# A change to a kernel

A Trainium2 kernel in raw Bass. Each change is traced through the code before it is run; then its result is given, and at the end why.

## The inputs

From the reference program:

~~~python
D_MODEL = 1024
BATCH = 1
SEQ = 512
DEPTH = 1
DEC_BATCH = 8
DEC_SEQ = 1
PAST_LEN = 4096
PAGE_SIZE = 128
D_A = D_MODEL
D_B = D_MODEL
N_MEM = 256
N_XHEADS = 4
D_XHEAD = D_MODEL // N_XHEADS
D_X = N_XHEADS * D_XHEAD
N_BRANCH = 3
K_A = 3
K_B = 31
D_FF = -(-8 * D_MODEL // (3 * 256)) * 256
SPLIT_SIZES = (D_A, D_A, D_A, D_B, D_B, D_X, N_BRANCH * D_MODEL)
D_IN = sum(SPLIT_SIZES)
EPS = 1e-6
kernel_name = "gated_branch_conv_xattn_decoder_step"
_drawn_inputs = setup_inputs
def setup_inputs(seed: int = 0) -> dict:
    key = jax.random.key(seed)
    ks = jax.random.split(key, 32)
    f32 = jnp.float32
    def nrm(k, shape, scale):
        return jax.random.normal(k, shape, f32) * scale
    def gain(k, shape):
        return 1.0 + 0.05 * jax.random.normal(k, shape, f32)
    L = DEPTH
    return {
        "x_prompt": nrm(ks[0], (BATCH, SEQ, D_MODEL), 1.0),
        "x_sample": nrm(ks[1], (DEC_BATCH, DEC_SEQ, D_MODEL), 1.0),
        "mem_prompt": nrm(ks[2], (BATCH, N_MEM, D_MODEL), 1.0),
        "cache_mem_k": nrm(ks[3], (L, DEC_BATCH, N_MEM, N_XHEADS, D_XHEAD), 1.0),
        "cache_mem_v": nrm(ks[4], (L, DEC_BATCH, N_MEM, N_XHEADS, D_XHEAD), 1.0),
        "state_conv_a": nrm(ks[5], (L, DEC_BATCH, K_A - 1, D_A), 1.0),
        "state_conv_b": nrm(ks[6], (L, DEC_BATCH, K_B - 1, D_B), 1.0),
        "norm_mix": gain(ks[7], (L, D_MODEL)),
        "w_in": nrm(ks[8], (L, D_MODEL, D_IN), D_MODEL ** -0.5),
        "b_gate": nrm(ks[9], (L, N_BRANCH * D_MODEL), 0.1),
        "conv_a_w": nrm(ks[10], (L, K_A, D_A), K_A ** -0.5),
        "w_out_a": nrm(ks[11], (L, D_A, D_MODEL), D_A ** -0.5),
        "conv_b_w": nrm(ks[12], (L, K_B, D_B), K_B ** -0.5),
        "conv_b_bias": nrm(ks[13], (L, D_B), 0.1),
        "ln_b_g": gain(ks[14], (L, D_B)),
        "ln_b_b": nrm(ks[15], (L, D_B), 0.1),
        "w_out_b": nrm(ks[16], (L, D_B, D_MODEL), D_B ** -0.5),
        "norm_mem": gain(ks[17], (L, D_MODEL)),
        "w_k": nrm(ks[18], (L, D_MODEL, N_XHEADS, D_XHEAD), D_MODEL ** -0.5),
        "w_v": nrm(ks[19], (L, D_MODEL, N_XHEADS, D_XHEAD), D_MODEL ** -0.5),
        "w_out_x": nrm(ks[20], (L, D_X, D_MODEL), D_X ** -0.5),
        "w_o": nrm(ks[21], (L, D_MODEL, D_MODEL), D_MODEL ** -0.5),
        "norm_ffn": gain(ks[22], (L, D_MODEL)),
        "w_ff_gate": nrm(ks[23], (L, D_MODEL, D_FF), D_MODEL ** -0.5),
        "w_ff_up": nrm(ks[24], (L, D_MODEL, D_FF), D_MODEL ** -0.5),
        "w_ff_down": nrm(ks[25], (L, D_FF, D_MODEL), D_FF ** -0.5),
        "norm_final": gain(ks[26], (D_MODEL,)),
    }
def setup_inputs(seed=0):
    import zlib
    import numpy as np
    out = dict(_drawn_inputs(seed))
    spreads = {}
    factors = {'ln_b_g': 3.178}
    for name, (base, spread) in spreads.items():
        noise = np.random.default_rng([zlib.crc32(name.encode()), seed]).standard_normal(out[name].shape)
        drawn = base * np.exp(spread * noise) if base else spread * noise
        out[name] = __import__('jax').numpy.asarray(drawn.astype(out[name].dtype))
    for name, factor in factors.items():
        out[name] = (out[name] * factor).astype(out[name].dtype)
    return out
~~~

## The kernel

This version passes the check below. Parts that the changes do not touch are left out, as marked.

~~~python
from contextlib import ExitStack
import numpy as np
import concourse.bass as bass
from concourse import mybir
P = 128
D = 1024
KT = D // P
TP, TS = 512, 8
TOK = TP + TS
HALF = TOK // 2
N_MEM, NH, DH = 256, 4, 256
K_A, K_B = 3, 31
D_FF = 2816
FT = D_FF // P
CW = 256
HK = KT // 2
EPS = 1e-6
BATCHES = ((0, 2), (2, 4), (4, 7))
# ... lines 19 to 24 stand in the diff
    0, 1, 2, 5, 8, 39, 40, 41, 42, 43)
C_KV, C_B, C_Q, C_CX, C_X, C_BA, C_A, C_GB, C_OB, C_WO, C_F, C_D, C_END = (
    0, 8, 16, 20, 28, 36, 40, 48, 52, 56, 60, 82, 94)
def number_uses():
    T, n = {}, 0
    def use(name, count=1):
        nonlocal n
        T[name] = n
        n += count
# ... lines 34 to 41 left out
    for h in range(NH):
# ... lines 43 to 45 left out
        use(f"q{h}1")
        if h == 0:
# ... lines 48 to 65 stand in the diff
    use("a", 16)
    use("gb", 10)
# ... lines 68 to 76 left out
def decoder_step(nc, x_prompt, x_sample, mem_prompt, cache_mem_k, cache_mem_v, state_conv_a,
# ... lines 78 to 82 left out
    ALU, ACT, AX = mybir.AluOpType, mybir.ActivationFunctionType, mybir.AxisListType
    T = number_uses()
    def chunks(w):
        return w.rearrange("(k p) n -> p k n", p=P)
    win = chunks(w_in[0])
    wk = chunks(w_k[0].rearrange("d h e -> d (h e)"))
# ... lines 89 to 101 stand in the diff
    def align(off):
        return -(-off // 32) * 32
    def at(name, shape, dt, off):
        size = 4 * int(np.prod(shape[1:]))
        used[name] = off + size
        return nc.alloc_sbuf_tensor_at(name, shape, dt, offset=base + off)
# ... lines 108 to 110 left out
    ACTV = KT * TOK
# ... lines 112 to 114 left out
    o_mg = align(o_ub + 4 * (KT + 1) * SLOT)
    o_h = o_mg + 4 * ACTV
# ... lines 117 to 124 left out
    xn = [part(b, 0) for b in (big_h, big_l)]
    br = [part(b, 1) for b in (big_h, big_l)]
# ... lines 127 to 132 left out
    o_p2h, o_p2l = o_bh + 8 * ACTV, o_bl + 8 * ACTV
# ... lines 134 to 140 left out
    ubyb = at("ubyb", [P, KT + 1, SLOT], f32, o_ub)
    merged = at("merged", [P, KT, TOK], f32, o_mg)
    yA = at("yA", [P, KT, TOK], f32, o_h)
    sgB = at("sgB", [P, KT, TOK], f32, o_h)
    h_sb = at("h_sb", [P, KT, TOK], f32, o_h)
    stage = [at(f"stage{n}", [P, D], f32, o_ub + 4 * D * n if n < 8 else o_h + 4 * D * (n - 6))
             for n in range(10)]
    prow = at("prow", [R_ALL, D], f32, o_h)
# ... lines 149 to 157 stand in the diff
    ys_st = at("ys_st", [TS, D], f32, o_ub + 16 * D)
    gfin = at("gfin", [P, D], f32, o_ub + 20 * D)
    junk = at("junk", [P, D], f32, o_ub + 24 * D)
    o = o_sm
    sg = at("sg", [P, 2, SG], f32, o)
    p_f = at("p_f", [P, 4, N_MEM], f32, o)
# ... lines 164 to 170 stand in the diff
    prm = at("prm", [P, KT, R_ALL], f32, o)
    o += 4 * KT * R_ALL
    ysb = at("ysb", [P, KT, TS], f32, o)
    o += 4 * KT * TS
    ysa = at("ysa", [P, KT, TS], f32, o)
    o += 4 * KT * TS
    ua_tail = at("ua_tail", [P, KT, TS + 2], f32, o)
# ... lines 178 to 188 stand in the diff
    o += 32
    st = at("st", [P, 64], f32, o)
    o += 256
    ss, rs_, mx, nb, rsum, rrec = (st[:, a:b] for a, b in ((0, 8), (8, 16), (16, 20), (20, 24), (24, 28), (28, 32)))
    mx32, nb32, rsum32, rrec32 = (st[0:NH * TS, 32 + n:33 + n] for n in range(4))
    ssy, rfin, t_ = st[:, 36:51], st[:, 51:56], st[:, 56:64]
    assert base + o <= nc.sbuf_usable_end, (base + o, nc.sbuf_usable_end)
    junk_norm = at("junk_norm", [P, D], f32, o_bh + 4 * (ACTV + KT * N_MEM))
    def flat(t):
        return t[:, :, :].rearrange("p a b -> p (a b)")
    prm_f, ubyb_f, merged_f, yA_f = flat(prm), flat(ubyb), flat(merged), flat(yA)
    def param(tile, row):
        if isinstance(tile, int):
            return prm[:, tile, row:row + 1]
        return prm_f[:, bass.ds(tile * R_ALL + row, 1)]
    ctx = ExitStack()
    with ctx:
        acc = [ctx.enter_context(nc.psum_tensor(f"acc{n}", [P, 2, 512], f32)) for n in range(4)]
        def sem(name):
            return ctx.enter_context(nc.semaphore(name))
        acc_done = sem("acc_done")
        acc_read = sem("acc_read")
# ... lines 211 to 218 left out
        ident_made = sem("ident_made")
# ... lines 220 to 236 left out
        at_hi = sem("at_hi")
        at_exp = sem("at_exp")
        at_max = sem("at_max")
        at_step = sem("at_step")
# ... lines 241 to 246 stand in the diff
        cv_step = sem("cv_step")
        cs_step = sem("cs_step")
        c_copied = sem("c_copied")
        u_used = sem("u_used")
        ca_step = sem("ca_step")
        v_hi = sem("v_hi")
# ... lines 253 to 256 left out
        a_sig = sem("a_sig")
        a_step = sem("a_step")
        gb_sig = sem("gb_sig")
        ln_step = sem("ln_step")
# ... lines 261 to 289 left out
        def halves(use):
            return acc[use % 4][:, :, 0:HALF]
# ... lines 292 to 297 left out
        def two(ap):
            return ap.rearrange("p (h t) -> p h t", h=2)
        def f(ap):
            return ap.bitcast(f32)
        @block.sync
        def _(sp):
# ... lines 304 to 359 left out
            sp.wait_ge(stored, 16 * 2)
            for s in range(2):
                sp.wait_ge(kv_stored[s], 16 * 4)
            sp.wait_ge(ubo_stored, 32)
            sp.wait_ge(uao_stored, 32)
            sp.wait_ge(y_out, 16 * 5)
        @block.gpsimd
        def _(pool):
            nc.gpsimd.memset(ident[:, :], 0.0).then_inc(ident_made, 1)
            nc.gpsimd.memset(ones[:, 0:4], 1.0 / D).then_inc(const_made, 1)
            nc.gpsimd.memset(ones[:, 4:8], EPS).then_inc(const_made, 1)
            nc.gpsimd.memset(st[:, :], 1.0).then_inc(stats_clear, 1)
# ... lines 372 to 379 stand in the diff
                    pool.wait_ge(w_hi, 2 * c + s + 1)
                    nc.gpsimd.tensor_tensor(w_l[:, c % 2, ks, :], w_raw[:, c % 2, ks, :], f(w_h[:, c % 2, ks, :]),
                                            ALU.subtract).then_inc(kv_w_lo, 1)
            for c in range(C_B, C_END):
                pool.wait_ge(w_neg, c - C_B + 1)
                pool.dma_start(w_l[:, c % 2, :, :].rearrange("p k n -> p (k n)"),
                               w_raw[:, c % 2, :, :].rearrange("p k n -> p (k n)"),
                               accum_op=ALU.add).then_inc(w_rest[c % 2], 16)
        @block.scalar
        def _(act):
            def done(use):
                act.wait_ge(acc_done, use + 1)
            def hi_part(slot, negative=True):
                for s in range(2):
                    ks = slice(s * HK, (s + 1) * HK)
                    nc.scalar.activation(w_h[:, slot, ks, :], w_raw[:, slot, ks, :], ACT.Copy).then_inc(w_hi, 1)
# ... lines 396 to 398 left out
            def split(c, slot, last_use=None):
                act.wait_ge(w_loaded[slot], (c // 2 + 1) * 16)
                if last_use is not None:
                    done(last_use)
                hi_part(slot, c >= C_B)
# ... lines 404 to 468 left out
            def probs_t(h):
                use = T[f"pt{h}"]
                done(use)
                nc.scalar.activation(pt_hl[0][:, :, :], acc[use % 4][:, :, :], ACT.Copy).then_inc(at_hi, 1)
            def out_t(h):
                use = T[f"o{h}"]
                done(use)
                nc.scalar.activation(br[0][:, 2 * h:2 * h + 2, 0:TP], acc[use % 4][:, :, :], ACT.Copy) \
                    .then_inc(at_hi, 1)
            for s in range(2):
                act.wait_ge(kv_stored[s], 16 * 4)
            def q_part(h, j):
# ... lines 481 to 484 left out
                nc.scalar.activation(two(q_hl[0][:, j, :]), halves(use), ACT.Copy).then_inc(q_hi, 1)
            for h in range(NH):
                split(C_Q + h + 1, (h + 1) % 2, T["b"] + 15 if h == 0 else T[f"q{h - 1}1"])
# ... lines 488 to 491 left out
                if h == 0:
                    act.wait_ge(acc_read, T["btail"] + 1)
                    act.dma_start(conv_b_prompt[0, 0], ubo[0:PAD, :]).then_inc(ubo_stored, 16)
# ... lines 495 to 505 stand in the diff
                if h == 0:
                    act.wait_ge(ubo_stored, 32)
                act.wait_ge(at_max, h + 1)
                for t in range(4):
                    nc.scalar.activation(p_f[:, t, :], acc[use % 4][:, t // 2, (t % 2) * N_MEM:(t % 2 + 1) * N_MEM],
# ... lines 511 to 555 stand in the diff
                        u0 = i * 8 + (t0 + 4 * p)
                        split_in_loop(i, 4, c0, 2 * p + 1, u0 - 1)
                        for j in range(2):
                            done(u0 + j)
                            act.wait_ge(acc_read, u0)
                            nc.scalar.activation(two(sg[:, j, 2:SG]), halves(t0 + 4 * p + j), ACT.Sigmoid,
                                                 bias=param(i * 4 + (2 * p + j), row)).then_inc(sig, 1)
                        split_in_loop(i, 4, c0, 2 * p + 2, u0 + 1)
            act.wait_ge(u_used, 1 + KT)
            gate_stage(T["x"], C_X, R_BG + BR_X, x_sig)
            for n in range(KT):
# ... lines 567 to 569 left out
                nc.scalar.activation(br[0][:, n, :], yA[:, n, :], ACT.Copy).then_inc(ba_hi, 1)
# ... lines 571 to 697 left out
        def _(dve):
            V = nc.vector
            def done(use):
                dve.wait_ge(acc_done, use + 1)
# ... lines 702 to 734 left out
            V.tensor_copy(prm[:, :, :], blocks(T["param"], R_ALL)).then_inc(acc_read, 1)
# ... lines 736 to 800 left out
            def conv(tile, steps):
                y = ubyb_f[:, bass.ds(tile * SLOT, TP)]
                for k in steps:
                    if not isinstance(tile, int) or tile or k:
                        dve.wait_ge(cv_step, tile * K_B + min(k, K_B))
                    if k == K_B:
                        V.scalar_tensor_tensor(
                            ubyb_f[:, bass.ds(tile * SLOT + TP, TS)], ubyb_f[:, bass.ds(tile * SLOT + (SLOT + PAD + TP), TS)],
                            param(tile, R_CB + K_B - 1), flat(ysb)[:, bass.ds(tile * TS, TS)], ALU.mult, ALU.add) \
                            .then_inc(cs_step, 1)
                        continue
                    u = ubyb_f[:, bass.ds(tile * SLOT + (SLOT + k), TP)]
                    w = param(tile, R_CB + k)
                    if k == 0:
                        ins = V.tensor_scalar(y, u, w, param(tile, R_CBIAS), ALU.mult, ALU.add)
                    else:
                        ins = V.scalar_tensor_tensor(y, u, w, y, ALU.mult, ALU.add)
                    ins.then_inc(cv_step, 1)
# ... lines 819 to 821 left out
            for i in range(2):
                for p in range(2):
# ... lines 824 to 834 left out
                    for j in range(2):
                        n = 4 * i + 2 * p + j
                        done(u0 + 2 + j)
                        V.tensor_tensor(two(ubyb[:, n + 1, PAD:SLOT]), halves(u0 + 2 + j), two(sg[:, j, 2:SG]),
                                        ALU.mult).then_inc(acc_read, 1 if j else 3)
# ... lines 840 to 842 left out
            def lo_part(use, dst, src, release=1):
                nonlocal hi_count
                hi_count += 1
                done(use)
                dve.wait_ge(at_hi, hi_count)
                ins = V.tensor_tensor(dst[1], src, f(dst[0]), ALU.subtract)
                if release:
                    ins.then_inc(acc_read, release)
            def q_lo(h, j):
                use = T[f"q{h}{j}"]
                done(use)
                dve.wait_ge(q_hi, 2 * h + j + 1)
                V.tensor_copy(qs_f[:, j, :], acc[use % 4][:, 1, HALF - TS:HALF])
                V.tensor_tensor(two(q_hl[1][:, j, :]), halves(use), two(f(q_hl[0][:, j, :])),
                                ALU.subtract).then_inc(acc_read, 1)
            def probs_lo(h, release=1):
                use = T[f"pt{h}"]
                lo_part(use, [q[:, :, :] for q in pt_hl], acc[use % 4][:, :, :], release)
# ... lines 861 to 878 stand in the diff
                scores = acc[use % 4][:, :, :].rearrange("p b (t m) -> p (b t) m", m=N_MEM)
                V.reduce_max(mx[:, :], scores, AX.X).then_inc(at_step, 1)
                dve.wait_ge(at_step, 2 * h + 1)
                V.tensor_scalar(nb[:, :], mx[:, :], -(DH ** -0.5), None, ALU.mult).then_inc(at_max, 1)
            def normalise(h, release):
                dve.wait_ge(at_exp, 4 * h + 4)
                V.reciprocal(rrec[:, :], rsum[:, :]).then_inc(at_step, 1)
                dve.wait_ge(at_step, 2 * h + 2)
                V.tensor_tensor(p_f[:, :, :], p_f[:, :, :],
                                rrec[:, :].rearrange("p (t m) -> p t m", m=1).broadcast_to([P, 4, N_MEM]),
                                ALU.mult).then_inc(acc_read, release)
            taps = (0, 14, 20, 25, 25)
            for h in range(NH):
# ... lines 892 to 894 left out
                if h:
                    probs_lo(h - 1)
                conv(2, range(taps[h], taps[h + 1]) if h else range(3, 8))
                q_lo(h, 1)
                if h == 0:
# ... lines 900 to 902 left out
                    conv(0, [K_B])
# ... lines 904 to 976 stand in the diff
                        dst = merged_f[:, bass.ds(i * (4 * TOK) + (2 * p + j) * TOK, TOK)]
# ... lines 978 to 984 stand in the diff
            dve.wait_ge(u_used, 1 + KT)
            for n in range(KT):
                done(T["ba"] + n)
                V.tensor_tensor(two(yA[:, n, :]), halves(T["ba"] + n), two(yA[:, n, :]), ALU.mult) \
# ... lines 989 to 1017 stand in the diff
                V.memset(mx[:, n // 2:n // 2 + 1], 0.0).then_inc(acc_read, 2)
            done(gb)
            for k in range(KT):
                ins = V.tensor_tensor(two(ubyb[:, k, 0:TOK]), two(ubyb[:, k, 0:TOK]), halves(gb), ALU.subtract)
                ins.then_inc(ln_sub, 1)
            dve.wait_ge(ln_sq, 1)
            V.tensor_copy(total, sg[:, 0, 0:TOK]).then_inc(acc_read, 1)
            dve.wait_ge(acc_read, gb + 1)
            for k in range(1, KT):
                dve.wait_ge(ln_sq, k + 1)
                V.tensor_tensor(total, total, sg[:, k % 2, 0:TOK], ALU.add).then_inc(ln_acc, 1)
# ... lines 1029 to 1033 left out
            V.reciprocal(sg[:, 1, 0:TOK], sg[:, 1, 0:TOK]).then_inc(acc_read, 1)
            dve.wait_ge(acc_read, gb + 6)
            def affine(k):
                V.scalar_tensor_tensor(ubyb[:, k, 0:TOK], ubyb[:, k, 0:TOK], param(k, R_LNG), sg[:, 1, 0:TOK],
                                       ALU.mult, ALU.mult).then_inc(z_aff, 1)
# ... lines 1039 to 1139 left out
        def _(pe):
            M = nc.tensor
            def free(use):
                if not isinstance(use, int) or use >= 4:
                    pe.wait_ge(acc_read, use - 3)
            def flip(out, src):
                rows = src.shape[0]
                return M.transpose(out, src, ident[0:rows, 0:rows])
# ... lines 1148 to 1172 left out
            def tile_lo(slot, j, use, x, k_at=0, ks=KT, stop=True, loaded=None):
# ... lines 1174 to 1177 left out
                for k in range(ks):
                    for b in range(2):
                        last = M.matmul(out[:, b, 0:HALF], w_l[:, slot, k, cols],
# ... lines 1181 to 1183 left out
            def tile(slot, j, use, x, c=None, beside=None):
                tile_hi(slot, j, use, x, first_half=c if c is None else (lambda s: 2 * c + s + 1), beside=beside)
                return tile_lo(slot, j, use, x, loaded=c)
            def chunk(c, slot, use, static, x, ready=None):
                def halves_of(s):
                    if isinstance(c, int):
                        return c * 2 + (s + 1)
                    return c[0] * (2 * c[1]) + (2 * c[2] + s + 1)
                for j in range(2):
                    free(use + j)
                    tile_hi(slot, j, static + j, x, ready=None if j else ready,
# ... lines 1195 to 1201 stand in the diff
                pe.wait_ge(row_scaled, n + 1)
                flip8(T["mem"] + n, stage[n], P)
            for c in range(8):
                use = T[f"kv{c}"]
                free(use)
# ... lines 1207 to 1223 left out
                last.then_inc(acc_done, 1)
# ... lines 1225 to 1248 left out
            def q_tile(h, j):
                use = T[f"q{h}{j}"]
                free(use)
                tile(h % 2, j, use, xn, c=None if j else C_Q + h).then_inc(acc_done, 1)
            def probs_t(h):
                use = T[f"pt{h}"]
                free(use)
                pe.wait_ge(acc_read, T[f"s{h}"] + 1)
                for t in range(4):
# ... lines 1258 to 1272 stand in the diff
                free(use)
                if h == 0:
                    pe.wait_ge(kv_lo, 4)
                pe.wait_ge(acc_read, T[f"pt{h}"] + 1)
                for e in range(2):
                    for m in range(2):
                        cols = slice(h * DH + e * P, h * DH + (e + 1) * P)
                        for n, (v, p) in enumerate(((0, 0), (0, 1), (1, 0))):
                            last = M.matmul(acc[use % 4][:, e, :], vM[v][:, m, cols], pt_hl[p][:, m, :],
                                            start=m == 0 and n == 0, stop=m == 1 and n == 2)
                last.then_inc(acc_done, 1)
            for h in range(NH):
# ... lines 1285 to 1288 left out
                if h == 0:
                    use = T["btail"]
                    free(use)
                    pe.wait_ge(acc_read, T["b"] + 16)
# ... lines 1293 to 1306 stand in the diff
                    for e in range(2):
                        for n, (q, k) in enumerate(((0, 0), (0, 1), (1, 0))):
                            last = M.matmul(acc[use % 4][:, t // 2, (t % 2) * N_MEM:(t % 2 + 1) * N_MEM],
                                            q_hl[q][:, e, t * P:(t + 1) * P], kT[k][:, 2 * h + e, :],
                                            start=e == 0 and n == 0, stop=e == 1 and n == 2)
# ... lines 1312 to 1364 stand in the diff
            use = T["ctail"]
            free(use)
            pe.wait_ge(u_used, 1 + KT)
            flip8_back(use, lambda k: ua_tail[:, k, :], slice(0, TS + 2), TS + 2)
            pairs(T["a"], C_A, (xn, br), (ba_lo, KT))
            def mean(use, src):
                free(use)
                for b in range(2):
                    last = M.matmul(acc[use % 4][:, b, 0:HALF], ones[:, 0:1].broadcast_to([P, P]),
                                    src[:, b * HALF:(b + 1) * HALF], start=True, stop=True)
                last.then_inc(acc_done, 1)
# ... lines 1376 to 1382 stand in the diff
            mean(gb + 5, ubyb[:, KT, :])
            chunk(C_GB + 2, 0, gb + 6, gb + 6, xn)
            chunk(C_GB + 3, 1, gb + 8, gb + 8, xn)
            for j in range(4):
                chunk(C_OB + j, j % 2, T["ob"] + 2 * j, T["ob"] + 2 * j, zb, None if j else (z_lo, 0))
# ... lines 1388 to 1471 left out
~~~

## The check

Each version is built for the chip and then run in the instruction-level simulator with its race detector on. The run must end, and the outputs must be finite and agree with the reference within bounds. A version can fail by a data race, a semaphore race, a deadlock, NaN or inf, wrong values, a read of memory that it has not written, or a refusal by the build. The simulator fills memory that was never written with NaN and refuses most reads of bytes that still belong to an earlier tile.

## Change 1, to the kernel above

~~~diff
--- before.py
+++ after.py
@@ -19,6 +19,7 @@
 PAD = K_B - 1
 SLOT = PAD + TOK
 SG = 2 + TOK
+MA = 16
 COL_AB, COL_AC, COL_AX, COL_BV, COL_BG, COL_Q, COL_GATE = (n * D for n in range(7))
 BR_A, BR_B, BR_X = range(3)
 (R_MEM, R_MIX, R_BG, R_CA, R_CB, R_CBIAS, R_LNG, R_LNB, R_FFN, R_ALL) = (
@@ -48,18 +49,17 @@
             use("btail")
         if h:
             use(f"o{h - 1}")
-            use(f"qb{h - 1}0")
-            use(f"qb{h - 1}1")
-        use(f"qt{h}")
+        use(f"qr{h}")
         use(f"s{h}")
     use("c0")
-    use("qb30")
     use("pt3")
     use("c1")
-    use("qb31")
     use("o3")
-    use("cx", 24)
-    T["ss"], T["sp"] = T["cx"], T["cx"] + 1
+    for q in range(1, 8):
+        use(f"cx{q}", 2)
+        if q in (3, 5, 7):
+            use(f"so{(q - 3) // 2}")
+    use("so3")
     use("x", 16)
     use("ba", 8)
     use("ctail")
@@ -89,13 +89,15 @@
     wv = chunks(w_v[0].rearrange("d h e -> d (h e)"))
     woa, wob, wox, wo = (chunks(w[0]) for w in (w_out_a, w_out_b, w_out_x, w_o))
     wfg, wfu, wfd = (chunks(w[0]) for w in (w_ff_gate, w_ff_up, w_ff_down))
-    kcache, vcache = (c[0].rearrange("s m h e -> (s m) (h e)").rearrange("(a p) c -> p a c", p=P)
+    kcache, vcache = (c[0].rearrange("s m h e -> (s m) (h e)").rearrange("(p a) c -> p a c", a=MA)
                       for c in (cache_mem_k, cache_mem_v))
     kout, vout = (o[0, 0].rearrange("m h e -> m (h e)").rearrange("(t p) c -> p t c", p=P)
                   for o in (mem_k_out, mem_v_out))
     xs_dram = x_sample.rearrange("s t d -> (s t) d")
     sa_dram = state_conv_a[0].rearrange("s j d -> (s j) d")
     sb_dram = state_conv_b[0].rearrange("s j d -> (s j) d")
+    sc_dram = nc.dram_tensor("sc_scratch", [NH, P, MA], f32).ap()
+    p_dram = nc.dram_tensor("p_scratch", [NH, P, MA], f32).ap()
     SB_ROWS = TS * PAD // 2
     base = -(-nc.sbuf_base // 32) * 32
     used = {}
@@ -149,9 +151,10 @@
     kv_f = at("kv_f", [P, 2, 2, CW], f32, o_h + 4 * D)
     q_hl = [at(f"q_{n}", [P, 2, TOK], f32r, o_h + 8 * TOK * i) for i, n in enumerate("hl")]
     pt_hl = [at(f"pt_{n}", [P, 2, TP], f32r, o_h + 16 * TOK + 8 * TP * i) for i, n in enumerate("hl")]
-    p32 = at("p32", [NH * TS, N_MEM], f32, o_h)
-    k_st = at("k_st", [P, 2 * TS, DH], f32, o_mg)
-    v_st = at("v_st", [P, 2, TS, DH], f32, o_mg)
+    k_st = at("k_st", [P, MA, DH], f32, o_mg)
+    v_st = [at("v_st0", [P, MA, DH], f32, o_mg), at("v_st1", [P, MA, DH], f32, o_p2h)]
+    o_acc = at("o_acc", [P, 2, 2, DH], f32, o_p2l)
+    ln_sum = at("ln_sum", [P, TOK], f32, o_p2l)
     uao = at("uao", [TS + 2, D], f32, o_p2h)
     hg = [at(f"hg_{n}", [P, KT, TOK], f32r, o_ub + 4 * ACTV * i) for i, n in enumerate("hl")]
     y_st = at("y_st", [P, 4, D], f32, o_ub)
@@ -164,7 +167,8 @@
     nrm_t = at("nrm_t", [P, KT, P], f32, o)
     ubo = at("ubo", [PAD + TS, D], f32, o)
     o = align(o + 8 * SG)
-    qs_hl = [at(f"qs_{n}", [TS, DH], f32r, o + 4 * DH * i) for i, n in enumerate("hl")]
+    qrep = at("qrep", [P, 2, DH], f32, o)
+    p32 = at("p32", [NH * TS, N_MEM], f32, o)
     o += 8 * DH
     ident = at("ident", [P, P], f32, o)
     o += 4 * P
@@ -178,11 +182,11 @@
     o += 4 * KT * (TS + 2)
     qs_f = at("qs_f", [P, 2, TS], f32, o)
     o += 64
-    sc = at("sc", [P, 2, NH * TS], f32, o)
+    sc = at("sc", [P, NH, MA], f32, o)
     o += 256
-    pT = at("pT", [P, 2, NH * TS], f32, o)
+    pT = at("pT", [P, NH, MA], f32, o)
     o += 256
-    ident_r = at("ident_r", [TS, TS], f32r, o)
+    sel = at("sel", [P, TS], f32, o)
     o += 32
     ones = at("ones", [P, 8], f32, o)
     eps = ones[:, 4:5]
@@ -241,6 +245,12 @@
         k_loaded = [sem("k_loaded0"), sem("k_loaded1")]
         v_loaded = [sem("v_loaded0"), sem("v_loaded1")]
         k_used = sem("k_used")
+        sel_made = sem("sel_made")
+        sc_out = sem("sc_out")
+        sc_rows = sem("sc_rows")
+        p_out = sem("p_out")
+        p_cols = sem("p_cols")
+        v_step = sem("v_step")
         ss_max = sem("ss_max")
         ss_exp = sem("ss_exp")
         ss_step = sem("ss_step")
@@ -372,8 +382,13 @@
             pool.wait_ge(ident_made, 1)
             nc.gpsimd.affine_select(out=ident[:, :], in_=ident[:, :], compare_op=ALU.not_equal, fill=1.0,
                                     base=0, pattern=[[-1, P]], channel_multiplier=1).then_inc(ident_made, 1)
-            pool.wait_ge(ident_made, 2)
-            nc.gpsimd.tensor_copy(ident_r[:, :], ident[0:TS, 0:TS]).then_inc(ident_made, 1)
+            nc.gpsimd.memset(sel[:, :], 1.0).then_inc(sel_made, 1)
+            pool.wait_ge(sel_made, 1)
+            nc.gpsimd.affine_select(out=sel[:, :], in_=sel[:, :], compare_op=ALU.is_ge, fill=0.0, base=0,
+                                    pattern=[[-MA, TS]], channel_multiplier=1).then_inc(sel_made, 1)
+            pool.wait_ge(sel_made, 2)
+            nc.gpsimd.affine_select(out=sel[:, :], in_=sel[:, :], compare_op=ALU.is_ge, fill=0.0, base=MA - 1,
+                                    pattern=[[MA, TS]], channel_multiplier=-1).then_inc(sel_made, 1)
             for c in range(C_B):
                 for s in range(2):
                     ks = slice(s * HK, (s + 1) * HK)
@@ -495,11 +510,8 @@
                     act.dma_start(conv_b_sample[0, :, PAD - 1, :], ubo[PAD:PAD + TS, :]).then_inc(ubo_stored, 16)
                 if h:
                     out_t(h - 1)
-                use = T[f"qt{h}"]
-                done(use)
-                nc.scalar.activation(qs_hl[0][:, :], acc[use % 4][0:TS, 0, 0:DH], ACT.Copy).then_inc(at_hi, 1)
                 if h:
-                    act.wait_ge(acc_read, T[f"qb{h - 1}0"] + 1)
+                    act.wait_ge(k_used, 2 * h - 1)
                     load_k(h, 0)
                 use = T[f"s{h}"]
                 done(use)
@@ -511,45 +523,53 @@
                                          ACT.Exp, bias=nb[:, t:t + 1], scale=DH ** -0.5,
                                          accum_out=rsum[:, t:t + 1]).then_inc(at_exp, 1)
                 if h:
-                    act.wait_ge(acc_read, T[f"qb{h - 1}1"] + 1)
+                    act.wait_ge(k_used, 2 * h)
                     load_k(h, 1)
-            def load_v(q):
-                h, n = divmod(q, 2)
-                act.dma_start(v_st[:, n, :, :], vcache[:, n * TS:(n + 1) * TS, h * DH:(h + 1) * DH]) \
-                    .then_inc(v_loaded[n], 16)
+            def load_v(h):
+                for n in range(2):
+                    act.dma_start(v_st[h % 2][:, n * TS:(n + 1) * TS, :],
+                                  vcache[:, n * TS:(n + 1) * TS, h * DH:(h + 1) * DH]).then_inc(v_loaded[h % 2], 16)
             def c_copy(n, use):
                 done(use)
                 nc.scalar.activation(two(sg[:, n, 2:SG]), halves(use), ACT.Copy).then_inc(c_copied, 1)
+            def sample_out(h):
+                use = T[f"so{h}"]
+                done(use)
+                nc.scalar.activation(br[0][:, 2 * h:2 * h + 2, TP:TOK],
+                                     acc[use % 4][:, 0, 0:2 * TS].rearrange("p (e s) -> p e s", e=2),
+                                     ACT.Copy).then_inc(v_hi, 1)
             split(C_CX + 1, 1, T["q31"])
             probs_t(3)
             c_copy(0, T["c0"])
-            act.wait_ge(k_used, 1)
-            load_v(0)
             c_copy(1, T["c1"])
             out_t(3)
-            use = T["ss"]
-            done(use)
+            load_v(1)
+            act.wait_ge(k_used, 8)
+            act.dma_start(sc_dram.rearrange("h p a -> p h a"), sc[:, :, :]).then_inc(sc_out, 16)
+            load_v(0)
+            split(C_CX + 2, 0, T["c1"])
+            act.wait_ge(sc_out, 16)
+            act.dma_start(p32[:, :], sc_dram.rearrange("h (s q) a -> (h s) (q a)", q=MA)).then_inc(sc_rows, 16)
             act.wait_ge(ss_max, 1)
-            nc.scalar.activation(p32[:, :], acc[use % 4][0:NH * TS, 0, 0:N_MEM], ACT.Exp, bias=nb32,
-                                 scale=DH ** -0.5, accum_out=rsum32).then_inc(ss_exp, 1)
-            act.wait_ge(acc_read, T["qb31"] + 1)
-            load_v(1)
-            for q in range(8):
-                u0 = T["cx"] + 3 * q
-                if q:
-                    split(C_CX + q + 1, (q + 1) % 2, u0 - 2 if q > 1 else T["c1"])
-                if q and q % 2 == 0:
+            nc.scalar.activation(p32[:, :], p32[:, :], ACT.Exp, bias=nb32, scale=DH ** -0.5,
+                                 accum_out=rsum32).then_inc(ss_exp, 1)
+            act.wait_ge(ss_step, 3)
+            act.dma_start(p_dram.rearrange("h (s q) a -> (h s) (q a)", q=MA), p32[:, :]).then_inc(p_out, 16)
+            for q in range(2, 8):
+                split(C_CX + q + 1, (q + 1) % 2, T[f"cx{q - 1}"] + 1)
+                if q == 2:
+                    act.wait_ge(p_out, 16)
+                    act.dma_start(pT[:, :, :], p_dram.rearrange("h p a -> p h a")).then_inc(p_cols, 16)
+                if q % 2 == 0:
+                    if q >= 4:
+                        act.wait_ge(v_step, MA * (q // 2 - 1))
+                        load_v(q // 2)
+                        sample_out(q // 2 - 2)
                     act.wait_ge(u_used, q + 1)
                     for n in range(2):
-                        c_copy(n, u0 + n)
-                use = u0 + 2
-                done(use)
-                h, n = divmod(q, 2)
-                nc.scalar.activation(br[0][:, 2 * h:2 * h + 2, TP + 4 * n:TP + 4 * n + 4],
-                                     acc[use % 4][:, 0, 0:8].rearrange("p (e s) -> p e s", e=2),
-                                     ACT.Copy).then_inc(v_hi, 1)
-                if q + 2 < 8:
-                    load_v(q + 2)
+                        c_copy(n, T[f"cx{q}"] + n)
+            for h in (2, 3):
+                sample_out(h)
             def gate_stage(t0, c0, row, sig):
                 with act.Fori(0, 2) as i:
                     for p in range(2):
@@ -861,18 +881,17 @@
             def out_lo(h, release=1):
                 use = T[f"o{h}"]
                 lo_part(use, [b[:, 2 * h:2 * h + 2, 0:TP] for b in br], acc[use % 4][:, :, :], release)
+            def query_rows(h):
+                use = T[f"qr{h}"]
+                done(use)
+                V.tensor_copy(qrep[:, h % 2, :], acc[use % 4][:, 0, 0:DH]).then_inc(acc_read, 1)
             def sample_scores(h, u):
                 dve.wait_ge(k_loaded[u], 16 * (h + 1))
-                use = T[f"qb{h}{u}"]
-                done(use)
-                for s in range(4):
-                    for m in range(2):
-                        a = (4 * u + s) * 2 + m
-                        col = (4 * u + s) * NH + h
-                        ins = V.scalar_tensor_tensor(
-                            k_st[:, a, :], k_st[:, a, :], 1.0, acc[use % 4][:, s // 2, (s % 2) * DH:(s % 2 + 1) * DH],
-                            ALU.mult, ALU.mult, accum_out=sc[:, m, col:col + 1])
-                return ins
+                dve.wait_ge(acc_read, T[f"qr{h}"] + 1)
+                for a in range(u * TS, (u + 1) * TS):
+                    ins = V.scalar_tensor_tensor(k_st[:, a, :], k_st[:, a, :], 1.0, qrep[:, h % 2, :],
+                                                 ALU.mult, ALU.mult, accum_out=sc[:, h, a:a + 1])
+                ins.then_inc(k_used, 1)
             def score_max(h):
                 use = T[f"s{h}"]
                 done(use)
@@ -904,73 +923,91 @@
                     conv(1, [K_B])
                 if h:
                     out_lo(h - 1)
-                    sample_scores(h - 1, 0).then_inc(acc_read, 1)
-                use = T[f"qt{h}"]
-                lo_part(use, [q[:, :] for q in qs_hl], acc[use % 4][0:TS, 0, 0:DH], 0)
+                    sample_scores(h - 1, 0)
+                query_rows(h)
                 score_max(h)
                 if h:
-                    sample_scores(h - 1, 1).then_inc(acc_read, 1)
+                    sample_scores(h - 1, 1)
                 else:
                     conv(2, range(8, 11))
-                normalise(h, 2)
+                normalise(h, 1)
                 if h == 0:
                     conv(2, range(11, taps[1]))
-            sample_scores(3, 0).then_inc(k_used, 1)
+            sample_scores(3, 0)
             dve.wait_ge(c_copied, 1)
-            probs_lo(3, 3)
+            probs_lo(3, 2)
+            sample_scores(3, 1)
             dve.wait_ge(c_copied, 2)
-            sample_scores(3, 1).then_inc(acc_read, 2)
-            use = T["ss"]
-            done(use)
-            V.reduce_max(mx32, acc[use % 4][0:NH * TS, 0, 0:N_MEM], AX.X).then_inc(ss_step, 1)
+            out_lo(3, 2)
+            V.memset(sg[:, :, 0:2], 0.0).then_inc(u_used, 1)
+            conv(2, range(taps[NH], CV))
+            dve.wait_ge(sc_rows, 16)
+            V.reduce_max(mx32, p32[:, :], AX.X).then_inc(ss_step, 1)
             dve.wait_ge(ss_step, 1)
             V.tensor_scalar(nb32, mx32, -(DH ** -0.5), None, ALU.mult).then_inc(ss_max, 1)
-            out_lo(3)
+            conv(3, range(0, 3))
             dve.wait_ge(ss_exp, 1)
             V.reciprocal(rrec32, rsum32).then_inc(ss_step, 1)
             dve.wait_ge(ss_step, 2)
             V.tensor_scalar(p32[:, :], p32[:, :], rrec32, None, ALU.mult).then_inc(ss_step, 1)
-            use = T["sp"]
-            done(use)
-            V.tensor_copy(pT[:, :, :], acc[use % 4][:, 0, 0:2 * NH * TS].rearrange("p (m c) -> p m c", m=2)) \
-                .then_inc(ss_step, 1)
-            V.memset(sg[:, :, 0:2], 0.0).then_inc(u_used, 1)
-            conv(2, range(taps[NH], CV))
-            with dve.Fori(0, 2) as i:
-                for p in range(2):
-                    u0 = i * 12 + (T["cx"] + 6 * p)
-                    def piece(n, use, static, release):
-                        done(use)
-                        dve.wait_ge(v_hi, i * 4 + (2 * p + n + 1))
-                        cols = slice(TP + 4 * n, TP + 4 * n + 4)
-                        h2 = bass.ds(i * 4 + 2 * p, 2)
-                        V.tensor_tensor(br[1][:, h2, cols], acc[static % 4][:, 0, 0:8].rearrange("p (e s) -> p e s", e=2),
-                                        f(br[0][:, h2, cols]), ALU.subtract).then_inc(acc_read, release)
-                    dve.wait_ge(c_copied, i * 4 + (2 * p + 2))
-                    piece(0, u0 + 2, T["cx"] + 6 * p + 2, 3)
-                    conv(i + 3, Q4[2 * p][:6])
-                    for j in range(2):
-                        n = i * 4 + (2 * p + j)
-                        done(u0 + (3 + j))
-                        V.tensor_tensor(two(sg[:, j, 2:SG]), halves(T["cx"] + 6 * p + 3 + j), two(sg[:, j, 2:SG]),
-                                        ALU.mult).then_inc(acc_read, 1)
-                        dve.wait_ge(acc_read, u0 + (4 + j))
-                        if j:
-                            piece(1, u0 + 5, T["cx"] + 6 * p + 5, 1)
-                        y = yA_f[:, bass.ds(n * TOK, TP)]
-                        V.tensor_scalar(y, sg[:, j, 0:TP], param(n, R_CA), None, ALU.mult).then_inc(ca_step, 1)
-                        V.scalar_tensor_tensor(yA_f[:, bass.ds(n * TOK + TP, TS)], sg[:, j, SG - TS:SG],
-                                               param(n, R_CA + 2), flat(ysa)[:, bass.ds(n * TS, TS)], ALU.mult, ALU.add)
-                        V.tensor_copy(flat(ua_tail)[:, bass.ds(n * (TS + 2), TS + 2)], sg[:, j, SG - TS - 2:SG])
-                        for k in (1, 2):
-                            dve.wait_ge(ca_step, i * 8 + (4 * p + 2 * j + k))
-                            V.scalar_tensor_tensor(y, sg[:, j, k:k + TP], param(n, R_CA + k), y, ALU.mult, ALU.add) \
-                                .then_inc(ca_step if k == 1 else u_used, 1)
-                        conv(i + 3, Q4[2 * p][6:] if j == 0 else Q4[2 * p + 1])
+            def sample_sum(h):
+                dve.wait_ge(p_cols, 16)
+                if h >= 2:
+                    done(T[f"so{h - 2}"])
+                for a in range(MA):
+                    if a % TS == 0:
+                        dve.wait_ge(v_loaded[h % 2], 32 * (h // 2) + (16 if a == 0 else 32))
+                    o_ = o_acc[:, h % 2, a % 2, :]
+                    v, p = v_st[h % 2][:, a, :], pT[:, h, a:a + 1]
+                    if a < 2:
+                        ins = V.tensor_scalar(o_, v, p, None, ALU.mult)
+                    else:
+                        dve.wait_ge(v_step, MA * h + a - 1)
+                        ins = V.scalar_tensor_tensor(o_, v, p, o_, ALU.mult, ALU.add)
+                    ins.then_inc(v_step, 1)
+            def sample_lo(h):
+                use = T[f"so{h}"]
+                done(use)
+                dve.wait_ge(v_hi, h + 1)
+                cols = slice(TP, TOK)
+                V.tensor_tensor(br[1][:, 2 * h:2 * h + 2, cols],
+                                acc[use % 4][:, 0, 0:2 * TS].rearrange("p (e s) -> p e s", e=2),
+                                f(br[0][:, 2 * h:2 * h + 2, cols]), ALU.subtract).then_inc(acc_read, 1)
+            C4 = (range(3, 14), range(14, 22), range(22, 24), range(24, CV))
+            for it in range(4):
+                if it >= 2:
+                    sample_lo(it - 2)
+                if it:
+                    dve.wait_ge(c_copied, 2 * it + 2)
+                    V.memset(mx[:, 1:2], 0.0).then_inc(acc_read, 2)
+                    sample_sum((0, 1, 3)[it - 1])
+                taps_3 = C4[it]
+                conv(3, taps_3[:len(taps_3) // 2])
+                for j in range(2):
+                    n, use = 2 * it + j, T[f"cx{2 * it + 1}"] + j
+                    done(use)
+                    V.tensor_tensor(two(sg[:, j, 2:SG]), halves(use), two(sg[:, j, 2:SG]),
+                                    ALU.mult).then_inc(acc_read, 1)
+                    dve.wait_ge(acc_read, use + 1)
+                    y = yA[:, n, 0:TP]
+                    V.tensor_scalar(y, sg[:, j, 0:TP], param(n, R_CA), None, ALU.mult).then_inc(ca_step, 1)
+                    V.scalar_tensor_tensor(yA[:, n, TP:TOK], sg[:, j, SG - TS:SG], param(n, R_CA + 2),
+                                           ysa[:, n, :], ALU.mult, ALU.add)
+                    V.tensor_copy(ua_tail[:, n, :], sg[:, j, SG - TS - 2:SG])
+                    for k in (1, 2):
+                        dve.wait_ge(ca_step, 2 * n + k)
+                        V.scalar_tensor_tensor(y, sg[:, j, k:k + TP], param(n, R_CA + k), y, ALU.mult, ALU.add) \
+                            .then_inc(ca_step if k == 1 else u_used, 1)
+                    if j == 0:
+                        conv(3, taps_3[len(taps_3) // 2:])
+                if it == 2:
+                    sample_sum(2)
+            for h in (2, 3):
+                sample_lo(h)
             with dve.Fori(0, 2) as i:
                 for p in range(2):
                     u0 = i * 8 + (T["x"] + 4 * p)
-                    conv(i + 5, Q4[2 * p])
+                    conv(i + 4, Q4[2 * p])
                     dve.wait_ge(x_sig, i * 4 + (2 * p + 2))
                     for j in range(2):
                         done(u0 + (2 + j))
@@ -978,7 +1015,7 @@
                         V.tensor_tensor(two(dst), halves(T["x"] + 4 * p + 2 + j), two(sg[:, j, 2:SG]),
                                         ALU.mult).then_inc(acc_read, 1 if j else 3)
                         if j == 0:
-                            conv(i + 5, Q4[2 * p + 1])
+                            conv(i + 4, Q4[2 * p + 1])
             def ba_lo_part(n):
                 dve.wait_ge(ba_hi, n + 1)
                 V.tensor_tensor(br[1][:, n, :], yA[:, n, :], f(br[0][:, n, :]), ALU.subtract).then_inc(ba_lo, 1)
@@ -989,29 +1026,35 @@
                     .then_inc(acc_read, 1)
                 if n:
                     ba_lo_part(n - 1)
-                conv(7, range(4 * n, 4 * n + 4))
+                conv(6, range(4 * n, 4 * n + 4))
             ba_lo_part(KT - 1)
             done(T["ctail"])
             V.tensor_copy(uao[:, :].rearrange("p (b c) -> p b c", b=2), acc[T["ctail"] % 4][0:TS + 2, :, :]) \
                 .then_inc(acc_read, 1)
-            dve.wait_ge(cs_step, KT)
-            dve.wait_ge(cv_step, KT * K_B)
+            dve.wait_ge(cs_step, KT - 1)
+            dve.wait_ge(cv_step, (KT - 1) * K_B)
+            for k in range(1, KT - 1):
+                V.tensor_tensor(ln_sum[:, :], ubyb[:, k, 0:TOK], ubyb[:, 0, 0:TOK] if k == 1 else ln_sum[:, :],
+                                ALU.add).then_inc(ln_step, 1)
+                dve.wait_ge(ln_step, k)
+            for it in range(4):
+                u0 = T["a"] + 4 * it
+                if it < 3:
+                    conv(KT - 1, (range(0, 11), range(11, 22), range(22, CV))[it])
+                else:
+                    dve.wait_ge(cs_step, KT)
+                    dve.wait_ge(cv_step, KT * K_B)
+                    V.tensor_tensor(ln_sum[:, :], ubyb[:, KT - 1, 0:TOK], ln_sum[:, :], ALU.add).then_inc(ln_step, 1)
+                dve.wait_ge(a_sig, 2 * it + 2)
+                for j in range(2):
+                    n, use = 2 * it + j, u0 + 2 + j
+                    done(use)
+                    V.tensor_tensor(two(sg[:, j, 2:SG]), halves(use), two(sg[:, j, 2:SG]), ALU.mult) \
+                        .then_inc(a_step, 1)
+                    dve.wait_ge(a_step, n + 1)
+                    V.tensor_tensor(merged[:, n, :], merged[:, n, :], sg[:, j, 2:SG], ALU.add) \
+                        .then_inc(acc_read, 1 if j else 3)
             total = ubyb[:, KT, 0:TOK]
-            for k in range(1, KT):
-                V.tensor_tensor(total, ubyb[:, k, 0:TOK], ubyb[:, 0, 0:TOK] if k == 1 else total, ALU.add) \
-                    .then_inc(ln_step, 1)
-                dve.wait_ge(ln_step, k)
-            with dve.Fori(0, 2) as i:
-                for p in range(2):
-                    u0 = i * 8 + (T["a"] + 4 * p)
-                    dve.wait_ge(a_sig, i * 4 + (2 * p + 2))
-                    for j in range(2):
-                        done(u0 + (2 + j))
-                        V.tensor_tensor(two(sg[:, j, 2:SG]), halves(T["a"] + 4 * p + 2 + j), two(sg[:, j, 2:SG]),
-                                        ALU.mult).then_inc(a_step, 1)
-                        dve.wait_ge(a_step, i * 4 + (2 * p + j + 1))
-                        dst = merged_f[:, bass.ds(i * (4 * TOK) + (2 * p + j) * TOK, TOK)]
-                        V.tensor_tensor(dst, dst, sg[:, j, 2:SG], ALU.add).then_inc(acc_read, 1 if j else 3)
             gb = T["gb"]
             def gates_read(n):
                 dve.wait_ge(gb_sig, n + 2)
@@ -1195,7 +1238,7 @@
                             first_half=None if j else halves_of)
                 for j in range(2):
                     tile_lo(slot, j, static + j, x, loaded=None if j else c).then_inc(acc_done, 1)
-            pe.wait_ge(ident_made, 3)
+            pe.wait_ge(ident_made, 2)
             pe.wait_ge(prow_in, 16 * 9)
             flip8(T["param"], prow, R_ALL)
             for n in range(2):
@@ -1258,15 +1301,14 @@
                     for m in range(2):
                         last = flip(acc[use % 4][:, m, t * P:(t + 1) * P], p_f[:, t, m * P:(m + 1) * P])
                 last.then_inc(acc_done, 1)
-            def sample_rows(h, u):
-                pe.wait_ge(at_max, h + 1)
-                use = T[f"qb{h}{u}"]
+            def query_rows(h):
+                use = T[f"qr{h}"]
                 free(use)
-                for s in range(4):
-                    row = ident_r[:, 4 * u + s:4 * u + s + 1].broadcast_to([TS, P])
-                    for n in range(2):
-                        last = M.matmul(acc[use % 4][:, s // 2, (s % 2) * DH:(s % 2 + 1) * DH], row,
-                                        qs_hl[n][:, :], start=n == 0, stop=n == 1)
+                pe.wait_ge(acc_read, T[f"q{h}1"] + 1)
+                for j in range(2):
+                    last = M.matmul(acc[use % 4][:, 0, j * P:(j + 1) * P],
+                                    qs_f[:, j, :].rearrange("p (s a) -> p s a", a=1).broadcast_to([P, TS, MA]),
+                                    ident[:, :], start=True, stop=True)
                 last.then_inc(acc_done, 1)
             def out_t(h):
                 use = T[f"o{h}"]
@@ -1293,14 +1335,7 @@
                     flip8_back(use, lambda k: ubyb[:, k + 1, :], slice(SLOT - TS - PAD, SLOT), PAD + TS)
                 if h:
                     out_t(h - 1)
-                    sample_rows(h - 1, 0)
-                    sample_rows(h - 1, 1)
-                use = T[f"qt{h}"]
-                free(use)
-                pe.wait_ge(acc_read, T[f"q{h}1"] + 1)
-                for j in range(2):
-                    last = flip(acc[use % 4][0:TS, 0, j * P:(j + 1) * P], qs_f[:, j, :])
-                last.then_inc(acc_done, 1)
+                query_rows(h)
                 use = T[f"s{h}"]
                 free(use)
                 for t in range(4):
@@ -1312,53 +1347,25 @@
                 last.then_inc(acc_done, 1)
             free(T["c0"])
             tile(0, 0, T["c0"], xn, c=C_CX).then_inc(acc_done, 1)
-            sample_rows(3, 0)
             probs_t(3)
             free(T["c1"])
             tile(0, 1, T["c1"], xn).then_inc(acc_done, 1)
-            sample_rows(3, 1)
             out_t(3)
-            use = T["ss"]
-            free(use)
-            pe.wait_ge(acc_read, T["qb31"] + 1)
-            for m in range(2):
-                last = flip(acc[use % 4][0:NH * TS, 0, m * P:(m + 1) * P], sc[:, m, :])
-            last.then_inc(acc_done, 1)
-            use = T["sp"]
-            free(use)
-            pe.wait_ge(ss_step, 3)
-            for m in range(2):
-                last = flip(acc[use % 4][:, 0, m * NH * TS:(m + 1) * NH * TS], p32[:, m * P:(m + 1) * P])
-            last.then_inc(acc_done, 1)
-            pe.wait_ge(ss_step, 4)
-            for q in range(8):
-                u0, (h, half) = T["cx"] + 3 * q, divmod(q, 2)
-                def sample_out(k, u0=u0, h=h, half=half):
-                    e, s = k // 4, k % 4
-                    for m in range(2):
-                        col = (4 * half + s) * NH + h
-                        last = M.matmul(acc[(u0 + 2) % 4][:, 0, k:k + 1], v_st[:, half, 2 * s + m, e * P:(e + 1) * P],
-                                        pT[:, m, col:col + 1], start=m == 0, stop=m == 1)
-                    return last
-                if q == 0:
-                    free(u0 + 2)
-                    pe.wait_ge(v_loaded[0], 16)
-                    piece_0 = sample_out
-                    continue
-                free(u0)
-                if q == 1:
-                    def beside(k):
-                        for n in ((), (), (), (0, 1), (2, 3), (4, 5), (6, 7))[k]:
-                            last = piece_0(n)
-                            if n == KT - 1:
-                                last.then_inc(acc_done, 1)
-                    tile(half, 0, u0, xn, c=C_CX + q, beside=beside).then_inc(acc_done, 1)
-                else:
-                    tile(half, 0, u0, xn, c=C_CX + q).then_inc(acc_done, 1)
-                free(u0 + 2)
-                pe.wait_ge(v_loaded[half], 16 * (h + 1))
-                tile(half, 1, u0 + 1, xn, beside=sample_out).then_inc(acc_done, 1)
-                sample_out(KT - 1).then_inc(acc_done, 1)
+            def sample_out(h):
+                use = T[f"so{h}"]
+                free(use)
+                pe.wait_ge(v_step, MA * (h + 1))
+                for e in range(2):
+                    for n in range(2):
+                        last = M.matmul(acc[use % 4][:, 0, e * TS:(e + 1) * TS], o_acc[:, h % 2, n, e * P:(e + 1) * P],
+                                        sel[:, :], start=n == 0, stop=n == 1)
+                last.then_inc(acc_done, 1)
+            pe.wait_ge(sel_made, 3)
+            for q in range(1, 8):
+                chunk(C_CX + q, q % 2, T[f"cx{q}"], T[f"cx{q}"], xn)
+                if q >= 3 and q % 2:
+                    sample_out((q - 3) // 2)
+            sample_out(3)
             pairs(T["x"], C_X, (xn, br), (acc_read, T["x"]))
             for j in range(4):
                 chunk(C_BA + j, j % 2, T["ba"] + 2 * j, T["ba"] + 2 * j, xn)
@@ -1376,7 +1383,7 @@
             gb = T["gb"]
             pe.wait_ge(const_made, 2)
             pe.wait_ge(ln_step, KT - 1)
-            mean(gb, ubyb[:, KT, :])
+            mean(gb, ln_sum[:, :])
             chunk(C_GB, 0, gb + 1, gb + 1, xn)
             chunk(C_GB + 1, 1, gb + 3, gb + 3, xn)
             pe.wait_ge(ln_acc, KT - 1)
~~~

### Trace

1. The hunks in order.
- `MA = 16` is added.
- Use numbering: `qt`, `qb*`, `ss`, `sp` go; `qr{h}`, `cx1..cx7` (2 each) and `so0..so3` come.
- `kcache`/`vcache` become `(p a)` with a=16; two DRAM scratch tensors are added.
- `k_st`, `v_st[0]` at `o_mg`; `v_st[1]` at `o_p2h`; `o_acc`, `ln_sum` at `o_p2l`; `qrep` and `p32` share the old `qs_hl` bytes; `sc`, `pT` reshaped; `sel` replaces `ident_r`.
- Six new semaphores.
- GpSimd builds `sel`.
- ACT: no `qs_hl`, `k_used` gates `load_k`, `load_v` issues two DMAs, softmax goes through DRAM, new `sample_out`.
- DVE: `query_rows`, `sample_scores`, `sample_sum`, `sample_lo`, unrolled conv and `a` stages, `ln_sum`.
- PE: `query_rows`, `chunk` for cx, `sample_out`, `mean(gb, ln_sum)`.

2. Layout. Cache row s*256+m equals p*16+a, so p = 16s+q and m = 16q+a. The scratch view `h (s q) a -> (h s) (q a)` gives row 8h+s, column 16q+a = m. The softmax row is right, and the way back, `h p a -> p h a`, matches. `sel` keeps p-16s>=0 and 15-p+16s>=0, so it is 1 exactly for p//16 = s. The three GpSimd instructions are separated by `sel_made` 1 and 2, and PE waits for 3.

3. `query_rows` on PE: the stationary operand is `qs_f[:, j, :]` broadcast to [P, 8, 16], 128 columns, and the moving operand is `ident`. Output row p holds q of sample p//16, fp32, in bank 0. Two start flags hit the same bank, but nothing accumulates after the first. `qs_f` is ordered by `acc_read >= T[q{h}1]+1`. The next head's `qs_f` write follows `done(q{h+1}0)`, later in PE's program-order completion. This closes.

4. `qrep` and `p32` overlap: `qrep` is 2048 bytes, `p32` 1024 bytes at the same start. The first write of `p32` is the `sc_rows` DMA, after `sc_out`, which follows `act.wait_ge(k_used, 8)`. The eighth `k_used` comes after the last `qrep` read. Head h writes `qrep[:, h%2]` while scores for h-1 read the other half; the read waits `acc_read >= T[qr{h}]+1`. This closes.

5. `k_used`: `sample_scores(h-1,0)` brings 2h-1 and `sample_scores(h-1,1)` brings 2h; `load_k(h,0)` and `load_k(h,1)` wait for these numbers. For h=3: 5 and 6. `k_loaded[u]` keeps a separate semaphore for each half, value 16*(h+1). The body of `load_k` is left out; its semaphore shape is unchanged in the waits.

6. `acc_read` order. In the head loop `query_rows` releases 1 and `normalise(h, 1)` releases s. After it, `probs_lo(3, 2)` covers c0 and pt3 behind `c_copied` 1, and `out_lo(3, 2)` covers c1 and o3 behind `c_copied` 2. `hi_count` loses one `lo_part` per head and ACT loses one `at_hi` per head, so they agree.
Let a = T[cx1]: cx2=a+2, cx3=a+4, so0=a+6, cx4=a+7, cx5=a+9, so1=a+11, cx6=a+12, cx7=a+14, so2=a+16, so3=a+17. DVE releases cx1 (1+1), then 2 by the memset for cx2, cx3, `sample_lo(0)`, 2 for cx4, cx5, `sample_lo(1)`, 2, cx7, so2, so3. That is the numbering order.

7. Is there a cycle? PE `sample_out(0)` needs `v_step` 16, from `sample_sum(0)` at it=1; that needs `p_cols`, issued by ACT at q=2 after cx1+1. `free(so0)` needs a+3, met by the memset before the sum. PE cx5+1 at a+10 needs a+7, so `sample_lo(0)`, which needs `v_hi` 1 from ACT at q=4; that only needs `v_step` 16 and so0. At q=6 ACT waits `v_step` 32, then `u_used` 7 after it=2; `sample_sum(2)` at the end of it=2 needs only `load_v(2)` from q=4. The last trip: `sample_sum(3)` needs so1 and `load_v(3)` from q=6. No cycle.

8. Memory of the new tiles. `load_v(0)` overwrites `k_st` after `k_used` 8. `load_v(1)` follows ACT's `done(T["o3"])`, so all PE reads of memory keys and values are over; the definitions that show what lies in `o_p2h` are left out. `load_v(2)` waits `v_step` 16 and `load_v(3)` waits 32. `o_acc` slot 0 is reused by h=2 behind `done(so0)`, slot 1 by h=3 behind `done(so1)`. Inside a sum, trip a waits `MA*h + a - 1`, so trip a-2 on the same accumulator has finished: a=2 waits 1, a=15 of h=3 waits 62.

9. `load_v` and its wait. Two DMAs run for each head: `for n in range(2): act.dma_start(...).then_inc(v_loaded[h % 2], 16)`, back to back, nothing between them. The reader: `dve.wait_ge(v_loaded[h % 2], 32 * (h // 2) + (16 if a == 0 else 32))`. For h=0 the wait before a=0 is 16, and before a=8 it is 32. Can the 16 be met without DMA n=0 having landed? The Trainium skill's DMA page says a DMA raises its semaphore through up to 16 engines that finish independently, that completion is not FIFO per issuing engine, and that two DMAs in flight sharing one semaphore let the later one's early increments fill the earlier one's count. Here 12 increments from n=0 and 4 from n=1 reach 16 while part of columns 0..7 is still pending.

10. Does some other wait order those DMAs before the sum? `dve.wait_ge(p_cols, 16)` follows a chain of later DMAs on the ACT queue (`sc_rows`, `p_out`, `p_cols`), each waited on by its own semaphore. No instruction on ACT waits on `v_loaded`, and `load_v(2)` and `load_v(3)` are issued after the `p_cols` DMA. The old code had one DMA in flight per `v_loaded[n]`; the new one has two. For h=2 the first wait is 48, met by either DMA of `load_v(2)`; for h=3 likewise. The wait of 32 or 64 is sound; the wait of 48 is not. The suspicion stands.

11. Softmax scalars: `ss_step` 1 after the max, `ss_max` after nb, `ss_exp`, `ss_step` 2, then 3 gates the `p_out` DMA. `sc_out`, `sc_rows`, `p_out`, `p_cols` each carry one DMA waited at 16. These close.

12. Weight slots: `split(C_CX+2, 0, T["c1"])`, then for q, slot (q+1)%2 after `T[cx{q-1}]+1`; q=7 splits C_X into slot 0 after cx6. Right.

13. Conv and sums: tile 3 finishes in C4, tiles 4 and 5 in the x loop, 6 in ba (0..31), 7 in the a stage. `ln_step` counts 6, then 7 at it=3, equal to PE's `KT - 1`. `ln_sum` overwrites `o_acc` after `sample_lo(3)` waited for so3. This closes.

14. The arithmetic, numbering and overlays hold as far as printed. The one fault found is the partial `v_loaded` wait: a count that increments of two unordered DMAs can meet, with the unordered read of `v_st` as its consequence. It is met at `sample_sum(2)`. The forecast is a semaphore race; the remaining doubt is whether the detector takes two DMAs of one queue as ordered.

Verdict before the run: it fails with a semaphore race (chance of passing: 27 in 100).

### Result

The version was refused by the build.

~~~text
AssertionError: matmul: the stationary operand (lhsT) lowers to [[16, 128], [1, 8], [0, 16]], which must be a [K, M] pattern with exactly one free dimension (got 3 dims including the partition dim); slice or rearrange lhsT so its free dims merge (the compiler back end: "RHS AP can only have one free dimension")
  line 1476, in kernel: decoder_step(nc, *args)
  line 1182, in decoder_step: @block.tensor
  line 1338, in _: query_rows(h)
  line 1309, in query_rows: last = M.matmul(acc[use % 4][:, 0, j * P:(j + 1) * P],
~~~

## Trying a fix

The message rejects `qs_f[:, j, :]` in `query_rows` as `lhsT`. [16, 128] is its partition dimension: 2*TS = 16 elements per row, 128 partitions. [1, 8] walks the samples and [0, 16] is the broadcast to `MA`. Steps 1 and 0 cannot merge, so two free dimensions remain where one is allowed. Step 3 passed this new line. The copies must be real: 128 dense columns for each j, 1024 bytes in all. `q_lo` can write them. A single `qrep` of 4*DH frees exactly that room, provided its rewrite follows `sample_scores(h - 1, 1)`; `k_used` 2h marks the last read. The other printed stationary operands, `o_acc` and `ones`, have one free dimension. The partial `v_loaded` wait that steps 9 and 10 found would follow, so it now counts both transfers.

~~~diff
--- before.py
+++ after.py
@@ -168,5 +168,6 @@
     ubo = at("ubo", [PAD + TS, D], f32, o)
     o = align(o + 8 * SG)
-    qrep = at("qrep", [P, 2, DH], f32, o)
+    qrep = at("qrep", [P, DH], f32, o)
+    qs_f = at("qs_f", [P, 2, P], f32, o + 4 * DH)
     p32 = at("p32", [NH * TS, N_MEM], f32, o)
     o += 8 * DH
@@ -181,6 +182,4 @@
     ua_tail = at("ua_tail", [P, KT, TS + 2], f32, o)
     o += 4 * KT * (TS + 2)
-    qs_f = at("qs_f", [P, 2, TS], f32, o)
-    o += 64
     sc = at("sc", [P, NH, MA], f32, o)
     o += 256
@@ -873,5 +872,7 @@
                 done(use)
                 dve.wait_ge(q_hi, 2 * h + j + 1)
-                V.tensor_copy(qs_f[:, j, :], acc[use % 4][:, 1, HALF - TS:HALF])
+                V.tensor_copy(qs_f[:, j, :].rearrange("p (s a) -> p s a", a=MA),
+                              acc[use % 4][:, 1, HALF - TS:HALF].rearrange("p (s a) -> p s a", a=1)
+                              .broadcast_to([P, TS, MA]))
                 V.tensor_tensor(two(q_hl[1][:, j, :]), halves(use), two(f(q_hl[0][:, j, :])),
                                 ALU.subtract).then_inc(acc_read, 1)
@@ -885,10 +886,10 @@
                 use = T[f"qr{h}"]
                 done(use)
-                V.tensor_copy(qrep[:, h % 2, :], acc[use % 4][:, 0, 0:DH]).then_inc(acc_read, 1)
+                V.tensor_copy(qrep[:, :], acc[use % 4][:, 0, 0:DH]).then_inc(acc_read, 1)
             def sample_scores(h, u):
                 dve.wait_ge(k_loaded[u], 16 * (h + 1))
                 dve.wait_ge(acc_read, T[f"qr{h}"] + 1)
                 for a in range(u * TS, (u + 1) * TS):
-                    ins = V.scalar_tensor_tensor(k_st[:, a, :], k_st[:, a, :], 1.0, qrep[:, h % 2, :],
+                    ins = V.scalar_tensor_tensor(k_st[:, a, :], k_st[:, a, :], 1.0, qrep[:, :],
                                                  ALU.mult, ALU.mult, accum_out=sc[:, h, a:a + 1])
                 ins.then_inc(k_used, 1)
@@ -925,10 +926,11 @@
                     out_lo(h - 1)
                     sample_scores(h - 1, 0)
-                query_rows(h)
                 score_max(h)
                 if h:
                     sample_scores(h - 1, 1)
+                    dve.wait_ge(k_used, 2 * h)
                 else:
                     conv(2, range(8, 11))
+                query_rows(h)
                 normalise(h, 1)
                 if h == 0:
@@ -957,5 +959,5 @@
                 for a in range(MA):
                     if a % TS == 0:
-                        dve.wait_ge(v_loaded[h % 2], 32 * (h // 2) + (16 if a == 0 else 32))
+                        dve.wait_ge(v_loaded[h % 2], 32 * (h // 2) + 32)
                     o_ = o_acc[:, h % 2, a % 2, :]
                     v, p = v_st[h % 2][:, a, :], pT[:, h, a:a + 1]
@@ -1308,6 +1310,5 @@
                 for j in range(2):
                     last = M.matmul(acc[use % 4][:, 0, j * P:(j + 1) * P],
-                                    qs_f[:, j, :].rearrange("p (s a) -> p s a", a=1).broadcast_to([P, TS, MA]),
-                                    ident[:, :], start=True, stop=True)
+                                    qs_f[:, j, :], ident[:, :], start=True, stop=True)
                 last.then_inc(acc_done, 1)
             def out_t(h):
~~~

The stationary operand becomes [1, 128] per partition. `qrep` and `qs_f` fill the old 8*DH bytes, and the total shrinks by 64. The `qr` release still precedes that of `s`, and no printed PE wait up to `s` needs it earlier. Both `v_loaded` waits count whole transfers, and the next ones are issued only after `v_step`. The remaining risk is an ordering or overlay in left-out lines that the refusal hid, so passing is likelier than not. Chance of passing: 62 in 100.

The patched version passed the check.

The run confirms that the dense `qs_f` builds and passes; it was not on a chip. The patch cures the refusal, but gives up two `qrep` halves and summing columns 0..7 before the second `load_v` transfer lands; a semaphore of its own for each `load_v` transfer in flight would allow the latter. That the `v_loaded` race "would follow" and the new `k_used` wait were not tested alone. Beside `o_acc` and `ones`, `w_l`, `vM` and `q_hl` are also printed stationary operands; each has one free dimension.

## Why change 1 failed

The rule comes from the message: after the partition dimension, a matmul's stationary operand may have only one free dimension. Before the change the broadcast operand in `sample_rows` was one `ident_r` column repeated at step 0, and `flip` took `qs_f[:, j, :]` as a plain run at step 1. Both kept the rule.

The `v_loaded` waits are a separate matter. Unless it counts both transfers in full, a wait must not be reachable by increments of a second transfer in flight that nothing orders behind the wait or behind the increments it counts.

On a chip. The build refuses this version, so no program exists and nothing reaches a chip.

The trace in hindsight. Step 3 went wrong. It wrote that the stationary operand is "`qs_f[:, j, :]` broadcast to [P, 8, 16], 128 columns" and went on to values, bank and ordering. It assumed that 8 times 16 columns serve as 128, without asking whether they form one dimension.

Steps 9 and 10 named a second fault, a wait of 48 on a `v_loaded` semaphore shared by two DMAs in flight. No run shows it alone: the build stopped first, and the patched version mends the operand and the wait together. For the wait of 48 the reasoning stands, since the second DMA's increments are ordered neither after the wait nor after the increments that it counts. Step 14 took this as the one fault and forecast a semaphore race; the build refused the operand of step 3 before any simulation.

To carry over. When a change gives a matmul a broadcast or rearranged stationary operand, write it as [step, count] pairs and check that everything after the partition pair merges into one dimension. A step-1 run followed by a step-0 repeat does not merge.
